# A change to a kernel

A Trainium2 kernel in Tile for eight cores. Each change is traced through the code before it is run; then its result is given, and at the end why.

## The inputs

From the reference program:

~~~python
D_MODEL = 2048
BATCH = 1
SEQ = 256
DEPTH = 2
N_A_LAYERS = DEPTH // 2
N_B_LAYERS = DEPTH - N_A_LAYERS
CONV_WIDTH = 31
CONV_DIM = D_MODEL
HEAD_DIM = 128
N_HEADS = D_MODEL // HEAD_DIM
ATTN_DIM = N_HEADS * HEAD_DIM
DILATED_GROUPS = ((128, 1), (512, 4), (2048, 16))
N_GROUPS = len(DILATED_GROUPS)
BLOCK = 128
N_BUCKETS = 32
MAX_EXACT = N_BUCKETS // 2
MAX_DISTANCE = 2048
EPS = 1e-6
kernel_name = "yoco_conformer_dilated_hybrid"
_drawn_inputs = setup_float32
def setup_float32(seed: int = 0) -> dict:
    key = jax.random.key(0)
    ks = jax.random.split(key, 16)
    f32 = jnp.float32
    D, E = D_MODEL, CONV_DIM
    nrm = lambda k, shape, scale: jax.random.normal(k, shape, f32) * scale
    return {
        "x": nrm(ks[0], (BATCH, SEQ, D), 1.0),
        "a_norm": 1.0 + nrm(ks[1], (N_A_LAYERS, D), 0.02),
        "a_w_in": nrm(ks[2], (N_A_LAYERS, D, 3 * E), D ** -0.5),
        "a_conv_w": nrm(ks[3], (N_A_LAYERS, CONV_WIDTH, E), CONV_WIDTH ** -0.5),
        "a_conv_b": nrm(ks[4], (N_A_LAYERS, E), 0.02),
        "a_ln_g": 1.0 + nrm(ks[5], (N_A_LAYERS, E), 0.02),
        "a_ln_b": nrm(ks[6], (N_A_LAYERS, E), 0.02),
        "a_w_out": nrm(ks[7], (N_A_LAYERS, E, D), E ** -0.5),
        "kv_norm": 1.0 + nrm(ks[8], (D,), 0.02),
        "w_kv": nrm(ks[9], (D, 2 * N_GROUPS * ATTN_DIM), D ** -0.5),
        "b_norm": 1.0 + nrm(ks[10], (N_B_LAYERS, D), 0.02),
        "b_w_in": nrm(ks[11], (N_B_LAYERS, D, (N_GROUPS + 1) * ATTN_DIM), D ** -0.5),
        "b_w_out": nrm(ks[12], (N_B_LAYERS, ATTN_DIM, D), ATTN_DIM ** -0.5),
        "rel_bias": nrm(ks[13], (N_BUCKETS, N_HEADS), 0.2),
        "final_norm": 1.0 + nrm(ks[14], (D,), 0.02),
    }
def setup_float32(seed=0):
    import zlib
    import numpy as np
    out = dict(_drawn_inputs(seed))
    spreads = {}
    factors = {'a_norm': 5.271,
     'a_conv_b': 3.67,
     'a_ln_g': 6.616,
     'a_ln_b': 7.917,
     'kv_norm': 8.0,
     'b_norm': 8.0,
     'rel_bias': 3.376,
     'final_norm': 2.785}
    for name, (base, spread) in spreads.items():
        noise = np.random.default_rng([zlib.crc32(name.encode()), seed]).standard_normal(out[name].shape)
        drawn = base * np.exp(spread * noise) if base else spread * noise
        out[name] = __import__('jax').numpy.asarray(drawn.astype(out[name].dtype))
    for name, factor in factors.items():
        out[name] = (out[name] * factor).astype(out[name].dtype)
    return out
def setup_inputs():
    return {k: jnp.asarray(v).astype(jnp.bfloat16) for k, v in setup_float32(0).items()}
~~~

## The kernel

This version passes the check below. Parts that the changes do not touch are left out, as marked.

~~~python
import math
import ml_dtypes
import numpy as np
from concourse import bass, mybir
BF = mybir.dt.bfloat16
HF = mybir.dt.float16
F32 = mybir.dt.float32
ACT = mybir.ActivationFunctionType
ALU = mybir.AluOpType
AX = mybir.AxisListType
ENG = mybir.EngineType
D = 2048
S = 256
KT = 16
TAPS = 31
PAD = TAPS - 1
EPS = 1e-6
HD = 128
NG = 3
NEG = -1.0e30
GROUP = [list(range(8))]
ALL = ("core_a", "core_b", "hbm")
def input_shard_spec():
    return {
# ... lines 25 to 32 left out
        "rel_bias": (None, ALL),
        "final_norm": (ALL,),
# ... lines 35 to 40 left out
def _tables():
    onehot = np.zeros((32, 384), np.float32)
    mask = np.zeros((2, NG, 384), np.float32)
# ... lines 44 to 49 left out
            mask[:, g, x] = 0.0 if ok else NEG
    return onehot, mask
def kernel(tc, ins, outs):
    nc = tc.nc
    onehot_np, mask_np = _tables()
    oh_d = nc.inline_tensor(onehot_np.astype(ml_dtypes.bfloat16), name="t5_onehot")
    mask_d = nc.inline_tensor(mask_np, name="dil_mask")
    jrev_d = nc.inline_tensor(np.ascontiguousarray(np.eye(128, dtype=np.float32)[::-1]).astype(ml_dtypes.bfloat16), name="jrev_c")
    with (
        tc.tile_pool(name="cst", bufs=1) as cst,
        tc.tile_pool(name="wts", bufs=8) as wts,
        tc.tile_pool(name="act", bufs=1) as sb,
        tc.tile_pool(name="tmp", bufs=2) as tmp,
        tc.tile_pool(name="drm", bufs=1, space=bass.MemoryType.DRAM) as drm,
        tc.tile_pool(name="ps", bufs=3, space=bass.MemoryType.PSUM) as ps,
        tc.tile_pool(name="psb", bufs=2, space=bass.MemoryType.PSUM) as psb,
        tc.tile_pool(name="pso", bufs=1, space=bass.MemoryType.PSUM) as pso,
    ):
        st_all = sb.tile([8, 2, 256], F32, name="st_all")
        y_all = sb.tile([128, 2, 8, 2, 128], HF, name="y_all")
        ss_all = sb.tile([8, 2, 128], F32, name="ss_all")
        xk_all = sb.tile([128, 2, 8, 2, 128], HF, name="xk_all")
        xb_all = sb.tile([128, 2, 8, 2, 128], HF, name="xb_all")
        o_all = y_all
        f_all = xk_all[:].rearrange("p h r c f -> p h r (c f)").bitcast(BF)
        fs_all = sb.tile([128, 2, 8, 1], F32, name="fs_all")
        with (
            tc.manual_schedule(engines={ENG.PE}),
            tc.collective(
                replica_groups=GROUP,
                shared_outs=[st_all[:], y_all[:], ss_all[:], xk_all[:], xb_all[:], fs_all[:]],
                sems=18,
            ) as cc,
        ):
            sems = list(cc.sems)
            def bcast(out_ap, in_ap, pattern):
                sem = sems.pop(0)
                inc = cc.remote_dma_broadcast_einops(out_ap, in_ap, remote_sem=sem, repeat=pattern)
                trig = cc.last_trigger
                cc.wait_inc(sem, inc, acquire=[out_ap])
                return trig
            def after(inst, dep):
                tc.add_manual_dep(
                    inst.ins,
                    dep.ins.name,
                    mybir.DependencyInfo(mybir.DependencyClass.Sync, mybir.DependencyReason.DATA),
                    reason="dma pacing",
                )
# ... lines 98 to 105 stand in the diff
            for ct in range(2):
                nc.scalar.dma_start(
                    out=rows[32 + 31 * ct:32 + 31 * ct + 31, :],
                    in_=ins["a_conv_w"][0, :, ct * 128:(ct + 1) * 128],
                )
            pid = nc.sync.partition_id()
            def wload(name, view, parts=2, dep=None):
                t = wts.tile([128, KT, 256], BF, tag="w", name=name)
                v = view.rearrange("(k p) e -> p k e", p=128)
                n = KT // parts
                for i in range(parts):
                    di = nc.sync.dma_start(out=t[:, i * n:(i + 1) * n, :], in_=v[:, i * n:(i + 1) * n, :])
                    if dep is not None:
                        after(di, dep)
                return t
            def colsl(w, part):
# ... lines 122 to 129 stand in the diff
            idf = cst.tile([128, 128], F32, name="idf")
            g.memset(idf[:], 1.0)
# ... lines 132 to 153 stand in the diff
            nc.vector.memset(epsb[:], EPS)
            mean_c = cst.tile([128, 1], BF, name="mean_c")
            nc.vector.memset(mean_c[:], 1.0 / D)
            mean_h = cst.tile([128, 1], HF, name="mean_h")
            nc.vector.memset(mean_h[:], 1.0 / D)
            ones8 = cst.tile([8, 128], F32, name="ones8")
            nc.vector.memset(ones8[:], 1.0)
            onesf = cst.tile([128, 128], F32, name="onesf")
            nc.vector.memset(onesf[:], 1.0)
            idh = cst.tile([128, 128], HF, name="idh")
            nc.vector.tensor_copy(idh[:], idf[:])
            idb = cst.tile([128, 128], BF, name="idb")
            nc.vector.tensor_copy(idb[:], idf[:])
            sc_bc = sb.tile([128, 2, 256], F32, name="sc_bc")
            sci_tok = sb.tile([128, 2], F32, name="sci_tok")
            pw = pso.tile([128, 512], F32, tag="po", name="pw")
            for i in range(9):
                nc.tensor.matmul(pw[:], wz_t[:, 0:128], wz_t[:], start=True, stop=True)
            def rstd_from(out, ms, tmp_tile):
                nc.scalar.activation(tmp_tile, ms, ACT.Ln, bias=epsb[:], scale=1.0)
                nc.scalar.activation(out, tmp_tile, ACT.Exp, scale=-0.5)
            def sigmoid(out, in_, w1, scale=-1.0):
                nc.scalar.activation(w1, in_, ACT.Exp, scale=scale)
# ... lines 177 to 186 stand in the diff
                    cs = slice(q * 512, (q + 1) * 512)
                    sq = tmp.tile([128, 512], BF, tag="sqj%d" % (q % 2), name="sq")
                    if q % 2 == 0:
                        nc.scalar.activation(
                            sq[:], xin[h][:, cs], ACT.Square, scale=D ** -0.5, accum_out=ssa[:, q:q + 1]
                        )
                    else:
                        nc.vector.scalar_tensor_tensor(
                            sq[:], xin[h][:, cs], 1.0 / D, xin[h][:, cs], ALU.mult, ALU.mult, accum_out=ssa[:, q:q + 1]
                        )
                ss = tmp.tile([128, 1], F32, tag="ss", name="ss")
# ... lines 198 to 280 stand in the diff
                    for i in range(TAPS):
                        nc.tensor.matmul(
                            p[:, ct, :],
                            dg[:, ct, i, :],
                            u[:, ct, h * 128 + i:h * 128 + i + 128],
                            start=(i == 0),
                            stop=(i == TAPS - 1),
                        )
                for ct in range(2):
                    nc.vector.tensor_scalar(c_sb[:, h, ct, :], p[:, ct, :], cb(ct), None, ALU.add)
                    nc.scalar.activation(csq[:, h, ct, :], p[:, ct, :], ACT.Square, bias=cb(ct))
            def stats(h):
                p = pso.tile([128, 512], F32, tag="po", name="pst")
                for ct in range(2):
                    nc.tensor.matmul(p[0:1, 0:128], mean_h[:], c_sb[:, h, ct, :], start=(ct == 0), stop=(ct == 1))
                for ct in range(2):
                    nc.tensor.matmul(p[0:1, 128:256], mean_c[:], csq[:, h, ct, :], start=(ct == 0), stop=(ct == 1))
# ... lines 298 to 325 stand in the diff
            bsrc = sb.tile([128, 2, 2, 128], HF, name="bsrc")
            def prep():
                for h in range(2):
                    dsc = tmp.tile([128, 2, 128], F32, tag="d", name="dsc")
                    for i in range(2):
                        nc.vector.tensor_scalar(dsc[:, i, :], idf[:], scs[h][:, i:i + 1], None, ALU.mult)
                    p = ps.tile([128, 512], F32, tag="pj", name="psc")
                    nc.tensor.matmul(p[:, 0:256], onesf[:], dsc[:].rearrange("p a b -> p (a b)"), start=True, stop=True)
                    nc.scalar.copy(sc_bc[:, h, :], p[:, 0:256])
                    pt = ps.tile([128, 4, 128], BF, tag="pj", name="pt")
# ... lines 336 to 361 stand in the diff
                        bsrc[:, h, ct, :], x1T[:, ct, hs], gb(ct), sc_bc[:, h, 0:128], ALU.mult, ALU.mult
                    )
                return sq
            def ssx(h, sq):
                p = pso.tile([128, 512], F32, tag="po", name="pss")
                for ct in range(2):
                    nc.tensor.matmul(p[0:1, 0:128], mean_c[:], sq[:, ct, :], start=(ct == 0), stop=(ct == 1))
                st = tmp.tile([1, 128], F32, tag="st3", name="st3")
                nc.vector.tensor_copy(st[:], p[0:1, 0:128])
                trig["e3s%d" % h] = bcast(ss_all[:, h, :], st[:], "R p f -> S (R p) f")
            rbc = sb.tile([128, S], F32, name="rbc")
            rtok = sb.tile([128, 2], F32, name="rtok")
            def rstdB(h):
                p = pso.tile([128, 512], F32, tag="po", name="pr")
                nc.tensor.matmul(p[:, 0:128], ones8[:], ss_all[:, h, :], start=True, stop=True)
                nc.tensor.matmul(p[:, 128:129], ss_all[:, h, :], ones8[:, 0:1], start=True, stop=True)
                l1 = tmp.tile([128, 129], F32, tag="l1", name="l1")
                rstd_from(l1[:], p[:, 0:129], l1[:])
                nc.vector.tensor_tensor(rtok[:, h:h + 1], l1[:, 128:129], sci_tok[:, h:h + 1], ALU.mult)
                nc.vector.tensor_tensor(rbc[:, h * 128:(h + 1) * 128], l1[:, 0:128], sc_bc[:, h, 128:256], ALU.mult)
            v_sb = sb.tile([128, 2, NG, 256], BF, name="v_sb")
            def mmV(gi, h):
                p = ps.tile([128, 512], F32, tag="pj", name="pV")
                for k in range(KT):
                    nc.tensor.matmul(
                        p[:, 0:256], xk_all[:, h, k // 2, k % 2, :], w_v[gi][:, k, :], start=(k == 0), stop=(k == KT - 1)
                    )
                return p
            def evV(gi, h, p):
                nc.scalar.mul(v_sb[:, h, gi, :], p[:, 0:256], rtok[:, h:h + 1])
            def projT(w, src, hd):
                p = ps.tile([128, 512], F32, tag="pj", name="pT")
                for k in range(KT):
                    nc.tensor.matmul(
                        p[:, 0:256],
                        w[:, k, hd * 128:(hd + 1) * 128],
                        src[:, :, k // 2, k % 2, :],
                        start=(k == 0),
# ... lines 400 to 462 stand in the diff
            szB = sb.tile([128, 2, S], F32, name="szB")
            y2 = sb.tile([128, 2, 2, 128], HF, name="y2")
            def projK(gi, hd):
                p = projT(w_k[gi], xk_all, hd)
                nc.vector.tensor_tensor(kT[:, hd, gi, :], p[:, 0:256], rbc[:], ALU.mult)
            def projQ(gi, hd):
                p = projT(w_q[gi], xb_all, hd)
                nc.vector.scalar_tensor_tensor(qT[:, hd, gi, :], p[:, 0:256], HD ** -0.5, rbc[:], ALU.mult, ALU.mult)
            def projZ(hd):
                p = projT(w_zb, xb_all, hd)
                zz = tmp.tile([128, S], F32, tag="zz", name="zz")
                nc.vector.tensor_tensor(zz[:], p[:, 0:256], rbc[:], ALU.mult)
                e = tmp.tile([128, S], F32, tag="ez", name="ez")
                sigmoid(e[:], zz[:], e[:])
                nc.vector.tensor_tensor(szB[:, hd, :], zz[:], e[:], ALU.mult)
            def att_s(hd, t):
                n = 128 * (t + 1)
                s = psb.tile([128, 1024], F32, tag="big", name="s")
                ts = slice(t * 128, (t + 1) * 128)
                banks = [[0, 1], [2]] if t == 1 else [[0, 1, 2]]
                for gs in banks:
                    lo, hi = gs[0], gs[-1] + 1
                    nc.tensor.matmul(s[:, lo * n:hi * n], jrev[:], brev[t][:, hd, lo:hi, :], start=True, stop=False)
                    for gi in gs:
                        nc.tensor.matmul(
                            s[:, gi * n:(gi + 1) * n], qT[:, hd, gi, ts], kT[:, hd, gi, 0:n], start=False, stop=(gi == gs[-1])
                        )
                sv = s[:, 0:NG * n]
                nm = tmp.tile([128, 1], F32, tag="nm", name="nm")
                nc.vector.reduce_max(nm[:], sv, axis=AX.X, negate=True)
                pe = tmp.tile([128, 768], BF, tag="pe", name="pe")
                den = tmp.tile([128, 1], F32, tag="den", name="den")
                nc.scalar.activation(pe[:, 0:NG * n], sv, ACT.Exp, bias=nm[:], accum_out=den[:])
                rd = tmp.tile([128, 1], F32, tag="rd", name="rd")
                nc.vector.reciprocal(rd[:], den[:])
                dr = tmp.tile([128, 128], BF, tag="dr", name="dr")
                nc.vector.tensor_scalar(dr[:], idb[:], rd[:], None, ALU.mult)
                return pe, dr
            def att_t(t, pe, dr):
                nblk = NG * (t + 1)
                ptp = psb.tile([128, 1024], F32, tag="big", name="ptp")
                for b in range(nblk):
                    nc.tensor.matmul(ptp[:, b * 128:(b + 1) * 128], pe[:, b * 128:(b + 1) * 128], dr[:], start=True, stop=True)
                pts = tmp.tile([128, 768], BF, tag="pts", name="pts")
                half = (nblk * 128) // 2
                nc.vector.tensor_copy(pts[:, 0:half], ptp[:, 0:half])
                nc.scalar.copy(pts[:, half:2 * half], ptp[:, half:2 * half])
                return pts
            def att_o(hd, t, pts, po):
                nb = t + 1
                for b in range(NG * nb):
                    gi, kb = b // nb, b % nb
                    nc.tensor.matmul(
                        po[:, t * 128:(t + 1) * 128],
                        v_sb[:, kb, gi, hd * 128:(hd + 1) * 128],
                        pts[:, b * 128:(b + 1) * 128],
                        start=(b == 0),
                        stop=(b == NG * nb - 1),
                    )
            def att_y(hd, t, po):
                ts = slice(t * 128, (t + 1) * 128)
                nc.vector.tensor_tensor(y2[:, t, hd, :], po[:, ts], szB[:, hd, ts], ALU.mult)
            def send_y(hd, t):
                bcast(o_all[:, t, :, hd, :], y2[:, t, hd, :], "R p f -> S p R f")
            x1r = sb.tile([128, 2, 256], F32, name="x1r")
            def x1tok(h):
                p = ps.tile([128, 512], F32, tag="pj", name="px")
# ... lines 530 to 536 stand in the diff
            for gi in range(NG):
                projQ(gi, 0)
            projK(0, 1)
            a00 = att_s(0, 0)
            a01 = att_s(0, 1)
            projK(1, 1)
            t00 = att_t(0, *a00)
            projK(2, 1)
            t01 = att_t(1, *a01)
            po = pso.tile([128, 512], F32, tag="po", name="po0")
            att_o(0, 0, t00, po)
            projQ(0, 1)
            att_o(0, 1, t01, po)
            projZ(0)
            for t in range(2):
                att_y(0, t, po)
                send_y(0, t)
            projQ(1, 1)
            projQ(2, 1)
            x1tok(0)
            x1tok(1)
            a10 = att_s(1, 0)
# ... lines 559 to 586 stand in the diff
                nc.scalar.activation(jk[:], x2[:, h, :], ACT.Square, scale=D ** -0.5, accum_out=fs[:, h, :])
                nc.vector.tensor_tensor(x2g[:, h, :], x2[:, h, :], gf[:], ALU.mult)
                bcast(fs_all[:, h], fs[:, h, :], "R p f -> S p R f")
                bcast(f_all[:, h], x2g[:, h, :], "R p f -> S p R f")
            o_d = outs[0].rearrange("o (t p) d -> p (o t) d", p=128)
            for h in range(2):
                sf = tmp.tile([128, 1], F32, tag="sf", name="sf")
                nc.vector.reduce_sum(sf[:], fs_all[:, h, :, 0], axis=AX.X)
                rstd_from(sf[:], sf[:], sf[:])
                ot = tmp.tile([128, 8, 256], BF, tag="xs", bufs=3, name="ot")
                nc.vector.tensor_scalar(ot[:], f_all[:, h], sf[:], None, ALU.mult)
                nc.sync.dma_start(out=o_d[:, h, :], in_=ot[:].rearrange("p r f -> p (r f)"))
~~~

## The check

Each version is built for the chip and then run in the instruction-level simulator with its race detector on. The run must end, and the outputs must be finite and agree with the reference within bounds. A version can fail by a data race, a semaphore race, a deadlock, NaN or inf, wrong values, a read of memory that it has not written, or a refusal by the build. The simulator fills memory that was never written with NaN and refuses most reads of bytes that still belong to an earlier tile. Tile gives a tile its slot at its first write; tiles of one tag take their slots in the order in which the code first writes them, while other ready work may be reordered; a deadlock over slots is found when the kernel is built. The race detector takes semaphore waits and drains, with what follows from them, as order. Queue order serves between TensorE's matmuls and transposes, except in the row-tile case below; on another engine it does not order a compute instruction's write after an earlier compute instruction's read, whatever the distance. It also counts as data races, when nothing orders them, two engines on one PSUM bank and 32-partition quadrant, reads included; two matmuls from different row tiles of one tiling mode into one bank and quadrant; and two Pool instructions in which different Q7 cores both read or both write the same 16 partitions, the cores being counted from each operand's start partition. A wait on an engine's compute instruction covers its earlier compute instructions. Most reads of SBUF or PSUM bytes last written under another tensor's name are refused, padding included.

## Change 1, to the kernel above

~~~diff
--- before.py
+++ after.py
@@ -98,8 +98,8 @@
             nc.scalar.preload_act_table_set("natural_log_exp_and_others")
             x_d = ins["x"].rearrange("o (t p) d -> p (o t) d", p=128)
             xin = [tmp.tile([128, D], BF, tag="xs", bufs=3, name="xin%d" % h) for h in range(2)]
-            for q in range(2):
-                nc.sync.dma_start(out=xin[0][:, q * 1024:(q + 1) * 1024], in_=x_d[:, 0, q * 1024:(q + 1) * 1024])
+            for q in range(4):
+                nc.sync.dma_start(out=xin[0][:, q * 512:(q + 1) * 512], in_=x_d[:, 0, q * 512:(q + 1) * 512])
             rows = cst.tile([128, 128], BF, name="rows")
             nc.vector.memset(rows[:], 0.0)
             nc.scalar.dma_start(out=rows[0:16, :], in_=ins["a_norm"][0, :].rearrange("(k p) -> k p", p=128))
@@ -122,8 +122,9 @@
                 return w[:, bass.ds(pid * 256 + part * D, 256)]
             a_w = ins["a_w_in"][0]
             w_b = wload("w_b", colsl(a_w, 1))
+            for q in range(2):
+                nc.sync.dma_start(out=xin[1][:, q * 1024:(q + 1) * 1024], in_=x_d[:, 1, q * 1024:(q + 1) * 1024])
             w_a = wload("w_a", colsl(a_w, 0))
-            nc.sync.dma_start(out=xin[1][:], in_=x_d[:, 1, :])
             w_z = wload("w_z", colsl(a_w, 2))
             w_oa = wload("w_oa", ins["a_w_out"][0])
             g = nc.gpsimd
@@ -132,22 +133,23 @@
             g.affine_select(
                 out=idf[:], in_=idf[:], compare_op=ALU.is_equal, fill=0.0, base=0, pattern=[[-1, 128]], channel_multiplier=1
             )
-            pidg = nc.gpsimd.partition_id()
+            rows_p = cst.tile([16, 128], BF, name="rows_p")
+            nc.vector.memset(rows_p[:], 0.0)
             for i, nm in enumerate(("a_conv_b", "a_ln_g", "a_ln_b", "kv_norm", "b_norm")):
                 v = ins[nm][0, :] if nm != "kv_norm" else ins[nm][:]
-                g.dma_start(out=rows[16 + 2 * i:18 + 2 * i, :], in_=v.rearrange("(k p) -> k p", p=128))
+                g.dma_start(out=rows_p[2 * i:2 + 2 * i, :], in_=v.rearrange("(k p) -> k p", p=128))
             xr = sb.tile([128, 2, 256], BF, name="xr")
-            g.dma_start(out=xr[:], in_=ins["x"][:, :, bass.ds(pidg * 256, 256)].rearrange("o (t p) d -> p (o t) d", p=128))
+            nc.sync.dma_start(out=xr[:], in_=ins["x"][:, :, bass.ds(pid * 256, 256)].rearrange("o (t p) d -> p (o t) d", p=128))
             oh = cst.tile([32, 384], BF, name="oh")
-            g.dma_start(out=oh[:], in_=oh_d[:, :])
+            nc.sync.dma_start(out=oh[:], in_=oh_d[:, :])
             rb = cst.tile([32, 2], BF, name="rb")
-            g.dma_start(out=rb[:], in_=ins["rel_bias"][:, :])
-            mk = cst.tile([2, NG, 384], F32, name="mk")
-            g.dma_start(out=mk[:], in_=mask_d[:, :, :])
+            nc.sync.dma_start(out=rb[:], in_=ins["rel_bias"][:, :])
+            mk = cst.tile([2 * NG, 384], F32, name="mk")
+            nc.sync.dma_start(out=mk[:], in_=mask_d.rearrange("a b f -> (a b) f"))
             gf = cst.tile([128, 256], BF, name="gf")
-            g.dma_start(out=gf[:], in_=ins["final_norm"][:].partition_broadcast(128))
+            nc.sync.dma_start(out=gf[:], in_=ins["final_norm"][:].partition_broadcast(128))
             jrev = cst.tile([128, 128], BF, name="jrev")
-            g.dma_start(out=jrev[:], in_=jrev_d[:, :])
+            nc.sync.dma_start(out=jrev[:], in_=jrev_d[:, :])
             wz_t = cst.tile([128, 512], BF, name="wz_t")
             nc.vector.memset(wz_t[:], 0.0)
             epsb = cst.tile([128, 1], F32, name="epsb")
@@ -177,10 +179,11 @@
                 nc.vector.tensor_scalar(w1, w1, 1e18, 1.0, ALU.min, ALU.add)
                 nc.scalar.activation(w1, w1, ACT.Ln)
                 nc.scalar.activation(out, w1, ACT.Exp, scale=-1.0)
-            prm_a = cst.tile([128, 16], F32, name="prm_a")
-            prm = cst.tile([128, 128], F32, name="prm")
+            prm_a = cst.tile([128, 96], F32, name="prm_a")
+            prm = cst.tile([128, 16], F32, name="prm")
             hT = sb.tile([128, 2, KT, 128], HF, tag="hT", name="hT")
             scs = []
+            rss = []
             def x_norm(h):
                 ssa = tmp.tile([128, 4], F32, tag="ssa", name="ssa")
                 for q in range(4):
@@ -198,83 +201,90 @@
                 nc.vector.reduce_sum(ss[:], ssa[:], axis=AX.X)
                 rs = tmp.tile([128, 1], F32, tag="rs", name="rs")
                 rstd_from(rs[:], ss[:], ss[:])
-                xs = tmp.tile([128, D], HF, tag="xs", bufs=3, name="xs")
-                for q in range(4):
-                    nc.vector.tensor_scalar(
-                        xs[:, q * 512:(q + 1) * 512], xin[h][:, q * 512:(q + 1) * 512], rs[:], None, ALU.mult
-                    )
+                dd = tmp.tile([128, 2, 128], BF, tag="dd", name="dd")
+                nc.vector.tensor_scalar(dd[:, 0, :], idf[:], rs[:], None, ALU.mult)
+                nc.vector.scalar_tensor_tensor(dd[:, 1, :], idf[:], rs[:], dd[:, 0, :], ALU.mult, ALU.subtract)
+                rss.append(rs)
+                return dd
+            def x_scale(h):
+                rs = rss[h]
                 sc = tmp.tile([128, 2], F32, tag="sc", name="sc")
                 nc.vector.tensor_scalar(sc[:, 0:1], rs[:], 1.0, None, ALU.min)
                 nc.vector.reciprocal(sc[:, 1:2], sc[:, 0:1])
                 nc.vector.tensor_copy(sci_tok[:, h:h + 1], sc[:, 1:2])
                 scs.append(sc)
-                return xs
-            def x_tr(h, xs):
+            def x_tr(h, dd):
                 for q in range(4):
-                    pt = ps.tile([128, 4, 128], HF, tag="pj", name="pt")
+                    pt = ps.tile([128, 4, 128], F32, tag="pj", name="pt")
                     for j in range(4):
                         k = q * 4 + j
-                        nc.tensor.transpose(pt[:, j, :], xs[:, k * 128:(k + 1) * 128], idh[:])
-                    if q % 2 == 1:
-                        for j in range(4):
-                            k = q * 4 + j
-                            nc.scalar.mul(hT[:, h, k, :], pt[:, j, :], prm_a[:, k:k + 1])
-                    else:
-                        nc.vector.tensor_tensor(
-                            hT[:, h, q * 4:q * 4 + 4, :],
-                            pt[:],
-                            prm_a[:, q * 4:q * 4 + 4].unsqueeze(2).to_broadcast([128, 4, 128]),
-                            ALU.mult,
-                        )
-            xs0 = x_norm(0)
+                        for i in range(2):
+                            nc.tensor.matmul(
+                                pt[:, j, :], xin[h][:, k * 128:(k + 1) * 128], dd[:, i, :], start=(i == 0), stop=(i == 1)
+                            )
+                    nc.vector.tensor_tensor(
+                        hT[:, h, q * 4:q * 4 + 3, :],
+                        pt[:, 0:3, :],
+                        prm_a[:, q * 4:q * 4 + 3].unsqueeze(2).to_broadcast([128, 3, 128]),
+                        ALU.mult,
+                    )
+                    nc.scalar.mul(hT[:, h, q * 4 + 3, :], pt[:, 3, :], prm_a[:, q * 4 + 3:q * 4 + 4])
+            dg = cst.tile([128, 2, TAPS, 128], BF, name="dg")
             pa = ps.tile([128, 512], BF, tag="pj", name="pa")
-            nc.tensor.transpose(pa[:, 0:16], rows[0:16, :], idb[0:16, 0:16])
-            nc.vector.tensor_copy(prm_a[:], pa[:, 0:16])
-            x_tr(0, xs0)
+            nc.tensor.transpose(pa[:, 0:96], rows[0:96, :], idb[0:96, 0:96])
+            nc.vector.tensor_copy(prm_a[:], pa[:, 0:96])
+            for ct in range(2):
+                g.affine_select(
+                    out=dg[:, ct],
+                    in_=prm_a[:, 32 + 31 * ct:63 + 31 * ct].unsqueeze(2).to_broadcast([128, TAPS, 128]),
+                    compare_op=ALU.is_equal,
+                    fill=0.0,
+                    base=0,
+                    pattern=[[0, TAPS], [-1, 128]],
+                    channel_multiplier=1,
+                )
+            x_tr(0, x_norm(0))
+            x_scale(0)
             u = sb.tile([128, 2, PAD + S], HF, name="u")
             nc.gpsimd.memset(u[:, :, 0:PAD], 0.0)
             szA = sb.tile([128, 2, S], F32, name="szA")
-            def projA(w, h):
+            def projA(w, h, mid=None):
                 p = ps.tile([128, 2, 128], F32, tag="pj", name="pA")
                 for ct in range(2):
                     for k in range(KT):
                         nc.tensor.matmul(
                             p[:, ct, :], w[:, k, ct * 128:(ct + 1) * 128], hT[:, h, k, :], start=(k == 0), stop=(k == KT - 1)
                         )
+                    if ct == 0 and mid is not None:
+                        mid()
                 return p
             def proj_b(h):
                 p = projA(w_b, h)
                 e = tmp.tile([128, 2, 128], F32, tag="eb", name="eb")
                 sigmoid(e[:], p[:], e[:])
                 return e
-            def proj_a(h, sg):
-                p = projA(w_a, h)
+            def proj_a(h, sg, mid=None):
+                p = projA(w_a, h, mid)
                 nc.vector.tensor_tensor(u[:, :, PAD + h * 128:PAD + (h + 1) * 128], p[:], sg[:], ALU.mult)
-            def proj_z(h):
-                p = projA(w_z, h)
+            def proj_z(h, mid=None):
+                p = projA(w_z, h, mid)
                 e = tmp.tile([128, 2, 128], F32, tag="eb", name="ez")
                 sigmoid(e[:], p[:], e[:])
                 nc.vector.tensor_tensor(szA[:, :, h * 128:(h + 1) * 128], p[:], e[:], ALU.mult)
             c_sb = sb.tile([128, 2, 2, 128], HF, name="c_sb")
             csq = sb.tile([128, 2, 2, 128], BF, name="csq")
             trig = {}
-            cb = lambda ct: prm[:, 16 + ct:17 + ct]
-            lg = lambda ct: prm[:, 18 + ct:19 + ct]
-            lb = lambda ct: prm[:, 20 + ct:21 + ct]
-            gk = lambda ct: prm[:, 22 + ct:23 + ct]
-            gb = lambda ct: prm[:, 24 + ct:25 + ct]
-            dg = cst.tile([128, 2, TAPS, 128], BF, name="dg")
+            cb = lambda ct: prm[:, 0 + ct:1 + ct]
+            lg = lambda ct: prm[:, 2 + ct:3 + ct]
+            lb = lambda ct: prm[:, 4 + ct:5 + ct]
+            gk = lambda ct: prm[:, 6 + ct:7 + ct]
+            gb = lambda ct: prm[:, 8 + ct:9 + ct]
+            nlb = lambda ct: prm[:, 10 + ct:11 + ct]
             def params():
                 pr = ps.tile([128, 512], BF, tag="pj", name="pr")
-                nc.tensor.transpose(pr[:, 0:128], rows[:], idb[:])
-                nc.vector.tensor_copy(prm[:], pr[:, 0:128])
-                for ct in range(2):
-                    for i in range(TAPS):
-                        wcol = prm[:, 32 + 31 * ct + i:33 + 31 * ct + i]
-                        if i % 2 == 0:
-                            nc.vector.tensor_scalar(dg[:, ct, i, :], idb[:], wcol, None, ALU.mult)
-                        else:
-                            nc.scalar.mul(dg[:, ct, i, :], idb[:], wcol)
+                nc.tensor.transpose(pr[:, 0:16], rows_p[:], idb[0:16, 0:16])
+                nc.vector.tensor_copy(prm[:], pr[:, 0:16])
+                nc.vector.tensor_scalar(prm[:, 10:12], prm[:, 4:6], -1.0, None, ALU.mult)
             def conv(h):
                 p = ps.tile([128, 2, 128], F32, tag="pj", name="pc")
                 for ct in range(2):
@@ -298,28 +308,38 @@
                 st = tmp.tile([1, 256], F32, tag="st", name="st")
                 nc.vector.tensor_copy(st[:], p[0:1, 0:256])
                 trig["e1%d" % h] = bcast(st_all[:, h, :], st[:], "R p f -> S (R p) f")
+            lnst = {}
             def lnA(h):
                 p = pso.tile([128, 2, 128], F32, tag="po", name="pl")
                 nc.tensor.matmul(p[:].rearrange("p a b -> p (a b)"), ones8[:], st_all[:, h, :], start=True, stop=True)
                 m2 = tmp.tile([128, 128], F32, tag="m2", name="m2")
                 nc.scalar.activation(m2[:], p[:, 0, :], ACT.Square)
                 d = tmp.tile([128, 2, 128], F32, tag="d", name="d")
-                nc.vector.tensor_tensor(
-                    d[:], c_sb[:, h, :, :], p[:, 0:1, :].to_broadcast([128, 2, 128]), ALU.subtract
-                )
                 va = tmp.tile([128, 128], F32, tag="va", name="va")
+                nc.vector.tensor_tensor(d[:, 0, :], c_sb[:, h, 0, :], p[:, 0, :], ALU.subtract)
                 nc.vector.tensor_tensor(va[:], p[:, 1, :], m2[:], ALU.subtract)
                 nc.vector.tensor_scalar(va[:], va[:], 0.0, None, ALU.max)
                 rstd_from(va[:], va[:], va[:])
-                nc.vector.tensor_tensor(d[:], d[:], va[:].unsqueeze(1).to_broadcast([128, 2, 128]), ALU.mult)
-                for ct in range(2):
-                    nc.vector.tensor_scalar(d[:, ct, :], d[:, ct, :], lg(ct), lb(ct), ALU.mult, ALU.add)
+                nc.vector.tensor_tensor(d[:, 1, :], c_sb[:, h, 1, :], p[:, 0, :], ALU.subtract)
+                lnst[h] = (d, va)
+            def lnY(h):
+                d, va = lnst[h]
                 e = tmp.tile([128, 2, 128], F32, tag="eb", name="ey")
-                sigmoid(e[:], d[:], e[:])
                 q = tmp.tile([128, 2, 128], F32, tag="q", name="q")
-                nc.vector.tensor_tensor(q[:], d[:], szA[:, :, h * 128:(h + 1) * 128], ALU.mult)
                 y = tmp.tile([128, 2, 128], HF, tag="y", name="y")
-                nc.vector.tensor_tensor(y[:], q[:], e[:], ALU.mult)
+                for ct in range(2):
+                    nc.vector.scalar_tensor_tensor(d[:, ct, :], d[:, ct, :], lg(ct), va[:], ALU.mult, ALU.mult)
+                    nc.scalar.activation(e[:, ct, :], d[:, ct, :], ACT.Exp, scale=-1.0, bias=nlb(ct))
+                for ct in range(2):
+                    nc.vector.tensor_scalar(e[:, ct, :], e[:, ct, :], 1e18, 1.0, ALU.min, ALU.add)
+                    nc.scalar.activation(e[:, ct, :], e[:, ct, :], ACT.Ln)
+                    nc.scalar.activation(e[:, ct, :], e[:, ct, :], ACT.Exp, scale=-1.0)
+                for ct in range(2):
+                    nc.vector.scalar_tensor_tensor(
+                        q[:, ct, :], d[:, ct, :], lb(ct), szA[:, ct, h * 128:(h + 1) * 128], ALU.add, ALU.mult
+                    )
+                for ct in range(2):
+                    nc.vector.tensor_tensor(y[:, ct, :], q[:, ct, :], e[:, ct, :], ALU.mult)
                 trig["e2%d" % h] = bcast(y_all[:, h], y[:], "R p c f -> S p R c f")
             x1T = sb.tile([128, 2, S], F32, name="x1T")
             xres = sb.tile([128, 2, S], F32, name="xres")
@@ -336,26 +356,27 @@
                     for ct in range(2):
                         nc.tensor.transpose(pt[:, ct, :], xr[:, h, ct * 128:(ct + 1) * 128], idb[:])
                     nc.vector.tensor_copy(xres[:, :, h * 128:(h + 1) * 128], pt[:, 0:2, :])
-            def outA(h):
+            def outA(h, mid=None):
                 hs = slice(h * 128, (h + 1) * 128)
                 ksrc = tmp.tile([128, 2, 128], HF, tag="ksrc", name="ksrc")
                 sq = tmp.tile([128, 2, 128], BF, tag="sqx", name="sqx")
-                p = ps.tile([128, 2, 128], F32, tag="pj", name="pO")
-                for ct in range(2):
+                for ct in range(2):
+                    p = ps.tile([128, 512], F32, tag="pj", name="pO")
                     for k in range(KT):
                         nc.tensor.matmul(
-                            p[:, ct, :],
+                            p[:, 0:128],
                             w_oa[:, k, ct * 128:(ct + 1) * 128],
                             y_all[:, h, k // 2, k % 2, :],
                             start=(k == 0),
                             stop=(k == KT - 1),
                         )
-                nc.vector.tensor_tensor(x1T[:, :, hs], p[:], xres[:, :, hs], ALU.add)
-                nc.scalar.activation(sq[:], x1T[:, :, hs], ACT.Square)
-                for ct in range(2):
+                    nc.vector.tensor_tensor(x1T[:, ct, hs], p[:, 0:128], xres[:, ct, hs], ALU.add)
                     nc.vector.scalar_tensor_tensor(
                         ksrc[:, ct, :], x1T[:, ct, hs], gk(ct), sc_bc[:, h, 0:128], ALU.mult, ALU.mult
                     )
+                    nc.scalar.activation(sq[:, ct, :], x1T[:, ct, hs], ACT.Square)
+                    if ct == 0 and mid is not None:
+                        mid()
                 trig["e3%d" % h] = bcast(xk_all[:, h], ksrc[:], "R p c f -> S p R c f")
                 for ct in range(2):
                     nc.vector.scalar_tensor_tensor(
@@ -400,63 +421,64 @@
                         stop=(k == KT - 1),
                     )
                 return p
-            sg0 = proj_b(0)
-            proj_a(0, sg0)
-            params()
-            xs1 = x_norm(1)
-            x_tr(1, xs1)
-            sg1 = proj_b(1)
-            conv(0)
-            proj_a(1, sg1)
-            stats(0)
-            prep()
-            proj_z(0)
-            lnA(0)
-            conv(1)
-            stats(1)
+            brev = []
+            def bias_tiles():
+                rb3 = cst.tile([32, 2, NG], BF, name="rb3")
+                nc.vector.tensor_copy(rb3[:], rb[:].unsqueeze(2).to_broadcast([32, 2, NG]))
+                pb = pso.tile([128, 512], F32, tag="po", name="pb")
+                nc.tensor.matmul(pb[0:2 * NG, 0:384], rb3[:].rearrange("p a b -> p (a b)"), oh[:], start=True, stop=True)
+                brow = cst.tile([2 * NG, 384], BF, name="brow")
+                nc.vector.tensor_tensor(brow[:], mk[:], pb[0:2 * NG, 0:384], ALU.add)
+                bd = drm.tile([2 * NG, 384], BF, name="bd")
+                g.dma_start(out=bd[:], in_=brow[:])
+                for t in range(2):
+                    n = 128 * (t + 1)
+                    bt = cst.tile([128, 2, NG, n], BF, name="brev%d" % t)
+                    src = bass.AP(bd[:].tensor, bd[:].offset + 128 * (1 - t), [[1, 128], [384, 6], [1, n]])
+                    g.dma_start(out=bt[:].rearrange("p a b f -> p (a b) f"), in_=src)
+                    brev.append(bt)
             w_kv = ins["w_kv"]
             b_w = ins["b_w_in"][0]
             w_v = [None] * NG
             w_k = [None] * NG
-            w_v[0] = wload("w_v0", colsl(w_kv, 1), dep=trig["e10"])
-            w_v[1] = wload("w_v1", colsl(w_kv, 3), dep=trig["e20"])
-            sq0 = outA(0)
-            proj_z(1)
+            w_v[0] = wload("w_v0", colsl(w_kv, 1))
+            sg0 = proj_b(0)
+            dd1 = x_norm(1)
+            proj_a(0, sg0)
+            x_tr(1, dd1)
+            x_scale(1)
+            sg1 = proj_b(1)
+            params()
+            conv(0)
+            proj_a(1, sg1, mid=lambda: stats(0))
+            w_v[1] = wload("w_v1", colsl(w_kv, 3), dep=trig["e10"])
+            bias_tiles()
+            prep()
+            proj_z(0, mid=lambda: lnA(0))
+            lnY(0)
+            w_k[0] = wload("w_k0", colsl(w_kv, 0), dep=trig["e20"])
+            conv(1)
+            proj_z(1, mid=lambda: stats(1))
+            w_v[2] = wload("w_v2", colsl(w_kv, 5), dep=trig["e11"])
+            sq0 = outA(0, mid=lambda: lnA(1))
+            lnY(1)
+            w_k[1] = wload("w_k1", colsl(w_kv, 2), dep=trig["e30"])
             ssx(0, sq0)
-            lnA(1)
-            w_v[2] = wload("w_v2", colsl(w_kv, 5), dep=trig["e30"])
-            w_k[0] = wload("w_k0", colsl(w_kv, 0), dep=trig["e21"])
+            w_k[2] = wload("w_k2", colsl(w_kv, 4), dep=trig["e21"])
             p = mmV(0, 0)
             rstdB(0)
             evV(0, 0, p)
+            evV(1, 0, mmV(1, 0))
             sq1 = outA(1)
-            evV(1, 0, mmV(1, 0))
+            p = mmV(2, 0)
             ssx(1, sq1)
-            evV(2, 0, mmV(2, 0))
-            rstdB(1)
+            evV(2, 0, p)
             for h in range(2):
                 trig["e3b%d" % h] = bcast(xb_all[:, h], bsrc[:, h], "R p c f -> S p R c f")
             dep = trig["e3b1"]
-            for gi in (1, 2):
-                w_k[gi] = wload("w_k%d" % gi, colsl(w_kv, 2 * gi), dep=dep)
             w_q = [wload("w_q%d" % gi, colsl(b_w, gi), dep=dep) for gi in range(NG)]
             w_zb = wload("w_zb", colsl(b_w, NG), dep=dep)
             w_ob = wload("w_ob", ins["b_w_out"][0], dep=dep)
-            pb = pso.tile([128, 512], F32, tag="po", name="pb")
-            nc.tensor.matmul(pb[0:2, 0:384], rb[:], oh[:], start=True, stop=True)
-            brow = cst.tile([2, NG, 384], BF, name="brow")
-            nc.vector.tensor_tensor(
-                brow[:], mk[:], pb[0:2, 0:384].unsqueeze(1).to_broadcast([2, NG, 384]), ALU.add
-            )
-            bd = drm.tile([2 * NG, 384], BF, name="bd")
-            nc.scalar.dma_start(out=bd[:].rearrange("(a b) f -> a b f", a=2), in_=brow[:])
-            brev = []
-            for t in range(2):
-                n = 128 * (t + 1)
-                bt = cst.tile([128, 2, NG, n], BF, name="brev%d" % t)
-                src = bass.AP(bd[:].tensor, bd[:].offset + 128 * (1 - t), [[1, 128], [384, 6], [1, n]])
-                nc.scalar.dma_start(out=bt[:].rearrange("p a b f -> p (a b) f"), in_=src)
-                brev.append(bt)
             kqT = sb.tile([128, 2, 2, NG, S], HF, tag="hT", name="kqT")
             kT = kqT[:, 0]
             qT = kqT[:, 1]
@@ -530,7 +552,10 @@
                 for ct in range(2):
                     nc.tensor.transpose(p[:, ct * 128:(ct + 1) * 128], x1T[:, ct, h * 128:(h + 1) * 128], idf[:])
                 nc.scalar.copy(x1r[:, h, :], p[:, 0:256])
-            for gi in range(NG):
+            p = mmV(0, 1)
+            rstdB(1)
+            evV(0, 1, p)
+            for gi in (1, 2):
                 evV(gi, 1, mmV(gi, 1))
             for gi in range(NG):
                 projK(gi, 0)
@@ -559,28 +584,31 @@
             a11 = att_s(1, 1)
             projZ(1)
             t10 = att_t(0, *a10)
-            po = pso.tile([128, 512], F32, tag="po", name="po1")
-            t11 = att_t(1, *a11)
-            att_o(1, 0, t10, po)
-            att_y(1, 0, po)
-            send_y(1, 0)
-            att_o(1, 1, t11, po)
-            att_y(1, 1, po)
-            send_y(1, 1)
             x2 = sb.tile([128, 2, 256], F32, name="x2")
             x2g = sb.tile([128, 2, 256], BF, name="x2g")
             fs = sb.tile([128, 2, 1], F32, name="fs")
             pf = [ps.tile([128, 512], F32, tag="pj", name="pF%d" % h) for h in range(2)]
-            for hd in range(2):
-                for h in range(2):
-                    for r in range(8):
-                        nc.tensor.matmul(
-                            pf[h][:, 0:256],
-                            o_all[:, h, r, hd, :],
-                            w_ob[:, 2 * r + hd, :],
-                            start=(hd == 0 and r == 0),
-                            stop=(hd == 1 and r == 7),
-                        )
+            def outB(h, hd):
+                for r in range(8):
+                    nc.tensor.matmul(
+                        pf[h][:, 0:256],
+                        o_all[:, h, r, hd, :],
+                        w_ob[:, 2 * r + hd, :],
+                        start=(hd == 0 and r == 0),
+                        stop=(hd == 1 and r == 7),
+                    )
+            outB(0, 0)
+            po = pso.tile([128, 512], F32, tag="po", name="po1")
+            att_o(1, 0, t10, po)
+            att_y(1, 0, po)
+            send_y(1, 0)
+            t11 = att_t(1, *a11)
+            outB(1, 0)
+            att_o(1, 1, t11, po)
+            att_y(1, 1, po)
+            send_y(1, 1)
+            outB(0, 1)
+            outB(1, 1)
             for h in range(2):
                 nc.vector.tensor_tensor(x2[:, h, :], pf[h][:, 0:256], x1r[:, h, :], ALU.add)
                 jk = tmp.tile([128, 256], BF, tag="jk", name="jk")
~~~

### Trace

1. Hunks in order.
   - x loads: `xin[0]` in quarters; `xin[1]` in halves after `w_b` (tag `xs`).
   - Parameters: new `rows_p` [16,128]; small loads go from `g` to `nc.sync`; `mk` becomes [6,384].
   - `prm_a` [128,96], `prm` [128,16].
   - `x_norm` returns `dd`, `x_scale` is new, and `x_tr` uses matmuls into an F32 bank (tag `pj`).
   - `dg` is built by `g.affine_select`. `projA` gains `mid`. Parameter columns are renumbered and `nlb` is new.
   - `lnA` is split, with `lnY` new. `outA` uses one `pj` tile per `ct`.
   - Main order: `bias_tiles` moves early (tag `po`, Pool DMAs); weight loads are re-paced; `rstdB(1)` moves.
   - Tail: `outB(h, hd)` is interleaved with `att_o`.

2. x pieces. Quarters 0..511, ..., 1536..2047 cover `xin[0]`; halves cover `xin[1]`. Tag `xs` now holds xin0, xin1, ot0 and ot1 in three slots. ot1 takes a slot whose x reads ended in `x_tr`. Nothing waits backwards.

3. Are all parameter rows written and indexed correctly? `rows` is memset over 128 rows, then gets rows 0..15 and rows 32+31ct..62+31ct, the last being 93. The transpose reads `rows[0:96]`, so 16..31, 94 and 95 are zeros, and `idb[0:96, 0:96]` matches K=96. `rows_p` is memset, then i=0 writes rows 0,1; i=2 rows 4,5; i=4 rows 8,9. The transpose gives conv_b 0-1, ln_g 2-3, ln_b 4-5, kv 6-7 and b_norm 8-9, which match `cb`, `lg`, `lb`, `gk`, `gb`. Columns 10:12 come from `prm[:, 4:6]` times -1 after the copy, and `nlb` reads them. `params()` precedes `conv(0)`, the first user of `cb`.

4. Does `dg` hold the diagonals? The affine value is p - j, with step 0 over taps, kept where it equals 0. The input is `prm_a[:, 32+31*ct:63+31*ct]` broadcast along j, giving w[p,i] at j=p and 0 elsewhere. Both operands are SBUF starting at partition 0, so Pool is legal, and the same cores serve the same partitions. The F32 to BF16 rounding is that of the removed multiplies.

5. `x_tr`. lhsT is `xin[h][:, k*128:...]` [tok, feat] BF and rhs is `dd[:, i, :]` [tok, tok] BF, so the output is x transposed times rs. `dd[:,0]` is the rounded diagonal and `dd[:,1]` the remainder, so the two products give a finer rs than `dd[:,0]` alone. Does `start` of j=1 harm j=0? The Trainium skill's PSUM page says `first_mm` clears bits of the whole bank, not data, and group j=0 is closed by then. For j=3, k=4q+3, columns `pt[:,3,:]`; the scalar multiply uses `prm_a[:, q*4+3]`. DVE reads 0:3 and ACT reads 3 in one 2 KiB bank, a collision if concurrent; Tile serializes two engines on one bank of a tensor. hT columns 4q..4q+3 are all written.

6. `x_scale(h)` reads `rss[h]`. Tag `rs` has two slots and two tiles. `scs` gets index 0 then 1 before `prep`; `sci_tok` is written before `rstdB`.

7. Bias. `rb3` column a*3+b is rb[:,a]; the matmul [32,6] by [32,384] gives `pb[0:6, 0:384]`. `mk` row a*3+b comes from `"a b f -> (a b) f"`. `bd` has the same row order as the removed rearranged write. The last index for t=1 is 127+255=382, and for t=0 128+127+127=382, both below 384. The write and the reads of `bd` now go through Pool. The Trainium skill's DMA page says one queue does not order a read after an earlier write, so a completion wait is needed. The handmade AP names `bd[:].tensor`, so Tile's tile history can supply it, as a RAW dependency on `bd`. No dtype cast appears in any load moved to sync, and `pid` is read on sync, where `xr` is now issued.

8. `lnA`/`lnY` algebra. d = c - mean; then d*lg*va; e = exp(-d - lb) through `nlb`; min 1e18, plus 1, Ln, Exp(-1) gives sigmoid; q = (d+lb)*szA. This equals the former result. Each `scalar_tensor_tensor` here has SBUF inputs starting at partition 0, so no cross-quadrant pair arises. Could `d` be recycled? Tag `d` with two slots is written as dsc0, dsc1, d(0), d(1). The dsc tiles end in `prep`, before `lnA(0)`. `va` has two tiles and two slots. `lnY(0)` is traced before `lnA(1)`.

9. PSUM slots. `ps` 3 banks + `psb` 4 + `pso` 1 = 8. Tag `po` runs pw, pst0, pb, pl0, pst1, pl1, pss0, pr0, pss1, pr1, po0, po1. Each is fully consumed by DVE or ACT reads whose inputs come from earlier PE work. `proj_a(1)` holds a `pj` tile while `stats(0)` takes `po`: c_sb(0) needs only `conv(0)`. In `outA(0)`, pO of ct=0 and ct=1 take separate banks while `lnA(1)` uses `po`. No cycle.

10. Weight slots, 8. w_b, w_a, w_z, w_oa, v0, v1, k0, v2 fill them. k1 needs w_b, whose last read is in `proj_b(1)`; k2 needs w_a (`proj_a(1)`). q0 needs w_z (`proj_z(1)`), q1 w_oa (`outA(1)`), q2 v0 (`mmV(0,1)`), w_zb v1 (`mmV(1,1)`), and w_ob a later slot such as v2 or k0. All those readers stand in PE order before `projQ(0,0)`, `projZ(0)` and `outB` respectively. Each `trig` key is set before use: e10 by `stats(0)` in the mid, e20 by `lnY(0)`, e11 by `stats(1)`, e30 by `outA(0)`, e21 by `lnY(1)`, e3b1 by the `xb_all` broadcast loop just before.

11. Semaphores. Broadcasts number 2 (e1) + 2 (e2) + 2 (e3) + 2 (e3s) + 2 (e3b) + 4 (`send_y`) + 4 (final) = 18, equal to `sems=18`, each popped once.

12. Could PE on all cores wait crosswise? `lnA(0)` inside `proj_z(0)` waits for e10, sent after `stats(0)`, earlier on each core. `outA(0)` waits for e20 from `lnY(0)`, which needs the finished `proj_z(0)`. `lnA(1)` inside `outA(0)` waits for e11, sent after `stats(1)` in `proj_z(1)`. `mmV(0,1)` waits for e31, sent by `outA(1)` before it.

13. Reused remote buffers. Does `send_y(0,0)` overwrite `y_all` at a core still in `outA(1)`? The sender's `projK(0,0)` reads both h of `xk_all`, so it needs every core's e31, whose `ksrc` follows that core's last y_all matmul. Does the final `f_all[:, 0]` overwrite `xk_all` under a reader? It needs `outB(0,1)`, hence every core's `send_y(1,0)`, after `att_o(1,0)`, which is after `projK(2,1)` and all `mmV` in PE order. Closed.

14. Tail. `outB(0,0)` starts pf0, `outB(0,1)` stops it; pf1 likewise, in another bank. `w_ob[:, 2r+hd]` is unchanged. `att_o(1,1)` writes po columns 128:256 while `att_y(1,0)` reads 0:128: one bank, serialized by Tile, and its start leaves data in place. `t11` takes a `psb` slot after the Exp reads of `s`. The fourth `send_y` precedes `outB(0,1)`.

15. Space: `dd` adds 1 KiB and `rows_p` 256 B, `prm_a` grows 320 B; `mk` and `brow` shrink by about 4.5 KiB. No growth.

16. Weighing. No fault was found. The riskiest new access is the Pool-queue read of `bd` through a handmade AP, closed by its naming `bd[:].tensor`. Next are the interplay of those Pool DMAs with the broadcasts, on which the Trainium skill does not say anything specific, and the zero-step `affine_select`, closed by the p - j count. A pass is forecast.

Verdict before the run: it passes the check (chance of passing: 81 in 100).

### Result

The version passed the check.

## Why change 1 passed

A near version read memory that it had not written, or went out of bounds:

~~~text
concourse.bass_interp.WorkerFailure: Worker process crashed during simulation: 1 (exit code 1), 2 (exit code 1), 3 (exit code 1), 4 (exit code 1), 5 (exit code 1), 6 (exit code 1), 7 (exit code 1), 8 (exit code 1)
Worker 1 raised RuntimeError: Attempt to read data for sbuf tensor szA_282 (id: 51) accessed memory that's uninitialized
(The other workers' errors are in this exception's `raised`, and on stderr.)
~~~

From that version to this one:

~~~diff
--- before.py
+++ after.py
@@ -309,4 +309,5 @@
                 nc.vector.tensor_copy(st[:], p[0:1, 0:256])
                 trig["e1%d" % h] = bcast(st_all[:, h, :], st[:], "R p f -> S (R p) f")
+            lnst = {}
             def lnA(h):
                 p = pso.tile([128, 2, 128], F32, tag="po", name="pl")
@@ -321,4 +322,7 @@
                 rstd_from(va[:], va[:], va[:])
                 nc.vector.tensor_tensor(d[:, 1, :], c_sb[:, h, 1, :], p[:, 0, :], ALU.subtract)
+                lnst[h] = (d, va)
+            def lnY(h):
+                d, va = lnst[h]
                 e = tmp.tile([128, 2, 128], F32, tag="eb", name="ey")
                 q = tmp.tile([128, 2, 128], F32, tag="q", name="q")
@@ -452,4 +456,5 @@
             prep()
             proj_z(0, mid=lambda: lnA(0))
+            lnY(0)
             w_k[0] = wload("w_k0", colsl(w_kv, 0), dep=trig["e20"])
             conv(1)
@@ -457,4 +462,5 @@
             w_v[2] = wload("w_v2", colsl(w_kv, 5), dep=trig["e11"])
             sq0 = outA(0, mid=lambda: lnA(1))
+            lnY(1)
             w_k[1] = wload("w_k1", colsl(w_kv, 2), dep=trig["e30"])
             ssx(0, sq0)
~~~

The easiest place to break is the `mid` callback. `proj_z(0, mid=lambda: lnA(0))` runs `lnA(0)` inside `projA`, after the `ct == 0` matmuls. That is before `proj_z` reaches `nc.vector.tensor_tensor(szA[:, :, h * 128:(h + 1) * 128], p[:], e[:], ALU.mult)`, the only write of those `szA` columns.

In the near version, `lnA` still contained the tail that multiplies by `szA[:, ct, h * 128:(h + 1) * 128]`. The read was therefore traced before its write. Dependencies follow the order in which the code traces accesses, so no wait could put the later write first. The message names `szA_282` as uninitialized. Likely this is the h=0 half, because `proj_z(1, ...)` stands whole before `outA(0, mid=lambda: lnA(1))`.

Here `lnA` ends at `lnst[h] = (d, va)`; it reads `ones8`, `st_all`, `c_sb`, `epsb` and its own `p`, `m2` and `va`, and never `szA`. `lnY(0)` follows the complete `proj_z(0, ...)`, so `szA` columns 0 to 127 are written first. The deciding rule, that a VectorE read of never-written SBUF is refused, comes from the check and the message.

The `d` and `va` handed through `lnst` stay alive until their last use in `lnY`, and two slots serve the one new tile per h that each tag gets after `prep()`.

On a chip. No chip run of this version is shown, and a pass in the simulator leaves that open.

The trace in hindsight. The forecast was right. Step 12 came nearest to the deciding order with "`lnY(0)`, which needs the finished `proj_z(0)`", but used it only for waits between cores. Step 8 checked the algebra and the tiles, and never asked who writes `szA` before `lnY` reads it. Step 16 ranked the `bd` read as riskiest, not this one.

Step 9 is false in "Each is fully consumed by DVE or ACT reads": `pw`, first in its list, has no reader; the other 11 tiles do.

Step 10 guessed the slot of `w_ob` ("such as v2 or k0"). The pass settles, for the simulator, the doubts about the Pool-queue `bd` access and the zero-step `affine_select`.

To carry over. When a callback is run in the middle of a producer function, list every buffer the callback reads and check that none is written only after the callback's call point in that producer.
